# Two attention-mLSTM layers with MLPs, then latent and gated linear attention

A Trainium2 kernel in Tile, and a series of changes to it. Each change is traced through the code, then its result is given.

`first_block` runs two layers: each normalises the tokens, then computes dilated attention and an mLSTM over 512 tokens, joins them through gates and ends with an MLP; `mla` and `gla` follow. Most products with weights run on the tensor engine as three float32r matmuls on high and low parts made by `split`, and PSUM results are read out by the scalar and vector engines. Many of the weights arrive by DMA through `stream`, in the order in which its `ahead` list was filled. `attention` and `mlstm` are Python generators whose steps are interleaved, so the order of their yields fixes the code order of their tiles. Tiles of one tag share that pool's slots, and generated semaphore waits order each read after its write and each reuse of a slot after its last read.

## The inputs

The reference program's inputs, by name, type and shape:

~~~text
x: float32 [1, 512, 1024]
positions: int32 [1, 512]
norm_mix_w: float32 [2, 1024]
w_in: float32 [2, 1024, 5640]
b_in: float32 [2, 5640]
conv_w: float32 [2, 4, 1024]
conv_b: float32 [2, 1024]
mlstm_norm_w: float32 [2, 512]
w_proj_att: float32 [2, 512, 1024]
w_proj_mlstm: float32 [2, 512, 1024]
w_out: float32 [2, 1024, 1024]
norm_mlp_w: float32 [2, 1024]
w_ff1: float32 [2, 1024, 4096]
w_ff2: float32 [2, 4096, 1024]
final_norm_w: float32 [1024]
c_2: float32 [1, 1024]
ctx_2: float32 [1, 256, 1024]
c_ctx_2: float32 [1024]
ada_w_2: float32 [2, 1024, 3072]
ada_b_2: float32 [2, 3072]
norm_g_2: float32 [2, 1024]
final_g_2: float32 [1024]
mla_w_in_2: float32 [1, 1024, 1696]
mla_q_norm_2: float32 [1, 384]
mla_w_uq_2: float32 [1, 384, 1536]
mla_kv_norm_2: float32 [1, 256]
mla_w_ukv_2: float32 [1, 256, 2048]
mla_w_out_2: float32 [1, 1024, 1024]
gla_w_in_2: float32 [1, 1024, 3104]
gla_w_gf_2: float32 [1, 16, 512]
gla_b_gf_2: float32 [1, 512]
gla_w_gb_2: float32 [1, 16, 512]
gla_b_gb_2: float32 [1, 512]
gla_o_norm_2: float32 [1, 256]
gla_w_out_2: float32 [1, 1024, 1024]
gqa_w_in_2: float32 [0, 1024, 2560]
gqa_q_norm_2: float32 [0, 64]
gqa_k_norm_2: float32 [0, 64]
gqa_w_out_2: float32 [0, 1024, 1024]
ssd_w_in_2: float32 [0, 1024, 5184]
ssd_conv_w_2: float32 [0, 5, 3072]
ssd_conv_b_2: float32 [0, 3072]
ssd_dt_bias_f_2: float32 [0, 32]
ssd_dt_bias_b_2: float32 [0, 32]
ssd_a_log_f_2: float32 [0, 32]
ssd_a_log_b_2: float32 [0, 32]
ssd_d_2: float32 [0, 32]
ssd_norm_2: float32 [0, 2048]
ssd_w_out_2: float32 [0, 2048, 1024]
~~~

## The kernel

This version passes the check below. Parts that the changes do not touch are left out, as marked.

~~~python
import itertools
import math
from contextlib import ExitStack
import numpy as np
import concourse.bass as bass
import concourse.tile as tile
from concourse import mybir
F32 = mybir.dt.float32
F32R = mybir.dt.float32r
I32 = mybir.dt.int32
U32 = mybir.dt.uint32
AF = mybir.ActivationFunctionType
OP = mybir.AluOpType
AX = mybir.AxisListType
PSUM = bass.MemoryType.PSUM
D = 1024
S = 512
EPS = 1e-6
NEG = -1.0e30
C_AQ, C_AK, C_AV, C_MQ, C_MK, C_MV, C_MO = (512 * i for i in range(7))
C_MI = 3584
C_GA, C_GB = 3592, 4616
WARM = 14
QUARTERS = ((0, 0), (0, 1), (1, 1), (1, 0))
def _tall(w, c0, n=128):
    k = w.shape[0] // 128
    return w[:, c0:c0 + n].reshape(k, 128, n).transpose(1, 0, 2).reshape(128, k * n)
def _wide(w, k0, c0, n=512):
    return w[k0 * 128:(k0 + 2) * 128, c0:c0 + n].reshape(2, 128, n).transpose(1, 0, 2).reshape(128, 2 * n)
def _cols(v):
    return v.reshape(-1, 128).T
# ... lines 32 to 49 left out
def pack_quarters(a, l):
    w = a["w_ff2"][l][0:3072].reshape(3, 2, 4, 128, 2, 512).transpose(0, 1, 4, 3, 2, 5)
    return np.stack([w[:, i, j] for i, j in QUARTERS], axis=1).reshape(12, 128, 2048)
def pack_cols(a, l):
    b = a["b_in"][l]
    cw = a["conv_w"][l].reshape(4, 8, 128).transpose(2, 0, 1).reshape(128, 32)
    return np.ascontiguousarray(np.concatenate([
        _cols(b[C_MQ:C_MV]), cw, _cols(a["conv_b"][l]), _cols(b[C_MO:C_MI]),
        _cols(b[C_GA:C_GB]), _cols(b[C_GB:]), _cols(a["mlstm_norm_w"][l]),
        np.pad(b[C_MI:C_GA], (0, 120))[:, None]], axis=1))
def pack_mla(a):
    w, uq, ukv, wo = (a[f"mla_{n}_2"][0] for n in ("w_in", "w_uq", "w_ukv", "w_out"))
    def halves(r):
        return r.reshape(r.shape[:-1] + (2, 2, 8)).swapaxes(-3, -2).reshape(r.shape)
# ... lines 64 to 79 left out
def pack_gla(a):
    w, wo = a["gla_w_in_2"][0], a["gla_w_out_2"][0]
    k, q = ([_tall(w, c + 128 * h) for h in range(4)] for c in (512, 0))
    v, gate = ([[_wide(w, 2 * i, c + 512 * b) for i in range(4)] for b in range(2)] for c in (1024, 2048))
    o = [[_wide(wo, 4 * kh + k, 512 * ch) for ch in range(2) for k in (0, 2)] for kh in range(2)]
    u = [_tall(np.tile(w[:, 3072:3104], (1, 4)), 0)] + k + q + v[0] + v[1]
    return _units(u + gate[0] + gate[1] + o[0] + o[1])
def _units(u):
    m = np.zeros((len(u), 128, 1024), np.float32)
    for i, x in enumerate(u):
        m[i, :, :x.shape[1]] = x
    return m
def pack_gates(a):
    g = np.zeros((32, 2, 512), np.float32)
    g[16:32, 0] = a["gla_w_gb_2"][0]
    g[0:16, 1] = a["gla_w_gf_2"][0]
    return np.tile(g.reshape(32, 1024), (4, 1))
def constants():
    i = np.arange(128)
    c = {"ident": np.eye(128, dtype=np.float32)}
    dist = i[:, None, None] - i[None, None, :] + 128 * np.array([3, 2, 1, 0])[None, :, None]
    n = ((dist >= 0) & (dist <= 128)).astype(int) + ((dist >= 0) & (dist % 4 == 0)) + ((dist >= 0) & (dist % 16 == 0))
# ... lines 102 to 119 left out
    c["inv"] = np.tile(inv.astype(np.float32), (128, 1))
    return c
def layout(a):
# ... lines 123 to 128 left out
    m["x"] = a["x"].reshape(S, D)
    m["first_w"] = np.ascontiguousarray(_cols(a["norm_mix_w"][0]))
    m["pos"] = np.ascontiguousarray(a["positions"].reshape(4, 128).T)
    for k in ("b_in", "norm_mix_w", "norm_mlp_w"):
        m[k] = a[k]
    m["mla"], m["gla"], m["gla_g"] = pack_mla(a), pack_gla(a), pack_gates(a)
# ... lines 135 to 147 left out
def f32(ap):
    return ap.bitcast(F32)
class Prog:
    def __init__(self, tc, A, ctx):
# ... lines 152 to 154 left out
        self.res.tile([128, 56], F32, name="pad")
# ... lines 156 to 158 left out
        self.mhalf = self.const.tile([128, 4], F32, name="mhalf")
        self.nc.gpsimd.memset(self.mhalf, -0.5)
        two = self.const.tile([128, 2], F32, name="zero")
# ... lines 162 to 164 left out
    def pool(self, name, bufs, stack=None, **kw):
        return (stack or self.ctx).enter_context(self.tc.tile_pool(name=name, bufs=bufs, reuse_waits="tile", **kw))
    def load(self, pool, key, shape, name, dtype=F32, ap=None, **kw):
        t = pool.tile(shape, dtype, name=name, **kw)
        self.nc.sync.dma_start(t, self.A[key] if ap is None else ap)
        return t
    def rows(self, pool, ap, n, name, **kw):
        t = pool.tile([128, n], F32, name=name, **kw)
        self.nc.sync.dma_start(t, bass.AP(tensor=ap.tensor, offset=ap.offset, ap=[[0, 128], [1, n]]))
        return t
    def psum(self, st, **banks):
        self.ps = {k: (self.pool("ps" + k, n, st, space=PSUM), 512 * b) for k, (n, b) in banks.items()}
    def bank(self, k):
        pool, n = self.ps[k]
        return pool.tile([128, n], F32, name=k)
    def bankA(self):
        return self.bank("A")
    def bankS(self):
        return self.bank("S")
    def bankT(self):
        return self.bank("T")
    def bankO(self):
        return self.bank("O")
    def bankB(self):
        return self.bank("B")
    def split(self, hi, lo, src, scale=None):
        nc = self.nc
        if scale is None:
            nc.scalar.activation(hi, src, AF.Copy)
            nc.vector.tensor_tensor(lo, src, f32(hi), op=OP.subtract)
        else:
            nc.scalar.activation(hi, src, AF.Copy, scale=scale)
            nc.vector.scalar_tensor_tensor(lo, src, scale, f32(hi), op0=OP.mult, op1=OP.subtract)
    def stream(self, key):
# ... lines 199 to 201 left out
        def fetch(n=1024, raw=None):
            raw = self.raw.tile([128, 1024], F32, name="raw") if raw is None else raw
            self.nc.sync.dma_start(raw[:, 0:n], units[state["i"]][:, 0:n])
            state["i"] += 1
            ahead.append(raw)
        def nxt(n=1024):
            if not ahead:
                fetch(n)
            raw = ahead.pop(0)
            w = self.spl.tile([128, 2, 1024], F32R, name="spl")
            self.split(w[:, 0, 0:n], w[:, 1, 0:n], raw[:, 0:n])
            return w
        nxt.state, nxt.fetch = state, fetch
        return nxt
    def mm3(self, ps, lh, ll, rh, rl, start, stop, **more):
        mm = self.nc.tensor.matmul
        mm(ps, lh, rh, start=start, stop=False, **more)
        mm(ps, lh, rl, start=False, stop=False, **more)
        mm(ps, ll, rh, start=False, stop=stop, **more)
    def rstd(self, ssq, n, name="rstd"):
        nc = self.nc
        w = ssq.shape[1]
        ms = self.sm.tile([128, w], F32, name="ms")
        nc.vector.tensor_scalar(ms, ssq, 1.0 / n, EPS, op0=OP.mult, op1=OP.add)
        r = self.sm.tile([128, w], F32, name=name)
        nc.gpsimd.tensor_tensor(r, ms, self.mhalf[:, 0:w], op=OP.pow)
        return r
def rms(P, dst, x, row, junk):
    ssq = P.sm.tile([128, 1], F32, name="ssq")
    P.nc.scalar.activation(junk, x, AF.Square, accum_out=ssq)
    r = P.rstd(ssq, D)
    P.nc.vector.scalar_tensor_tensor(dst, x, r, row, op0=OP.mult, op1=OP.mult)
def act_of(tiles):
    return lambda k: (tiles[k // 4][:, 0, k % 4], tiles[k // 4][:, 1, k % 4])
def cut(a):
    return lambda t, k: tuple(v[:, t * 128:(t + 1) * 128] for v in a(k))
def trig_tables(P, ck, one):
# ... lines 239 to 241 left out
    posf = one.tile([128, 4], F32, name="posf")
    nc.vector.tensor_copy(posf, pos)
    ang = one.tile([128, 2, 4, 8], F32, name="ang")
# ... lines 245 to 249 left out
    rn = one.tile([128, 2, 4, 8], F32, name="rn")
# ... lines 251 to 259 left out
    trig = ck.tile([128, 2, 4, 8], F32, name="trig")
    nc.scalar.activation(trig, ang, AF.Sin)
    return tuple(trig[:, i][:, :, None, :].to_broadcast([128, 4, 8, 8]) for i in range(2))
def first_block(P, xs, pool):
# ... lines 264 to 268 left out
    for l in range(2):
        mixing = ExitStack()
        rest = P.pool("big", 1, mixing)
        tmp, one, pp = (P.pool(n, k, mixing) for n, k in (("tmp", 2), ("one", 1), ("pp", 3)))
        def big(i, dtype=F32R):
            return (pool if i < 3 else rest).tile([128, 2, 4, 512], dtype, name="big", tag=f"big{i}")
        W = P.stream(f"wl{l}")
        first = []
        if l == 0:
            def load_x(t):
                nc.sync.dma_start(xs[t], A["x"][t * 128:(t + 1) * 128])
            load_x(0)
            P.ident = P.load(P.const, "k_ident", [128, 128], "ident")
            norm = FirstNorm(P, xs, one, tmp, big)
            land = big(3, F32).rearrange("p a k n -> p (a k n)").rearrange("p (i n) -> p i n", i=4)
            load_x(1)
            for i in (0, 1):
                W.fetch(raw=land[:, i])
            for i in (2, 3):
                W.fetch(raw=land[:, i])
            for t in (2, 3):
                load_x(t)
            nil = tmp.tile([128, 512], F32R, name="nil", tag="yf")
            nc.vector.tensor_copy(nil, P.zero.to_broadcast([128, 512]))
# ... lines 293 to 295 left out
            for t in range(4):
                norm(t)()
                if t == 0:
                    first += [W() for _ in range(4)]
# ... lines 300 to 303 left out
            pair_r = ck.tile([128, 4], F32R, name="pair_r")
            nc.scalar.activation(pair_r, pair[:, 0:4], AF.Copy)
        act = act_of(norm.dst)
        still = cut(act)
        cl = P.load(tmp, f"cl{l}", [128, 73], "cl")
        b_qk, cw, cb = cl[:, 0:8], cl[:, 8:40], cl[:, 40:48]
        hb = tmp.tile([128, 24], F32, name="hb")
        nc.vector.tensor_scalar(hb, cl[:, 48:72], 0.5, None, op0=OP.mult)
        hb_mo, hb_ga, hb_gb, h_nw = hb[:, 0:4], hb[:, 4:12], hb[:, 12:20], hb[:, 20:24]
        def wide_z(c, evac):
            b = P.rows(one, A["b_in"][l][c:c + 512], 512, "bias")
            us = first[:] or [W() for _ in range(4)]
            first.clear()
            for t in range(4):
                ps = P.bankA()
                wide_acc(P, ps, us, still, t, 8)
                evac(t, ps, b)
                yield
        def tall(ps, w, a, ks, n0=0, n1=512, off=0):
            u = w.rearrange("p s (k n) -> p s k n", n=128)
            for i, k in enumerate(ks):
                hi, lo = a(k)
                P.mm3(ps[:, n0:n1], u[:, 0, off + i], u[:, 1, off + i], hi[:, n0:n1], lo[:, n0:n1],
                      i == 0, i == len(ks) - 1)
        qk = big(2, F32)
        av = vp.tile([128, 4, 512], F32, name="av", tag="av")
        for i, (c, dst) in enumerate(((C_AQ, qk[:, 0]), (C_AK, qk[:, 1]), (C_AV, av))):
# ... lines 331 to 333 left out
            if i < 2:
                z = dst.rearrange("p t (h d) -> p t h d", d=64)
                t1, t2 = z[:, :, :, 0:8], z[:, :, :, 8:16]
                ro = one.tile([128, 4, 4, 8, 8], F32, name="ro", tag="q4")
# ... lines 338 to 343 left out
        graw = one.tile([128, 64], F32, name="graw")
        nc.sync.dma_start(graw, A[f"wg{l}"])
        gw = one.tile([128, 2, 8, 8], F32R, name="gw")
        P.split(gw[:, 0], gw[:, 1], graw.rearrange("p (k n) -> p k n", n=8))
        psg = P.bankA()
        for k in range(8):
            hi, lo = act(k)
            P.mm3(psg[0:8], gw[:, 0, k], gw[:, 1, k], hi, lo, k == 0, k == 7)
        spread8 = P.load(one, "k_spread", [8, 2, 128], "spread8", tag="som")
        spread_r = one.tile([8, 2, 128], F32R, name="spread_r", tag="Mb")
        nc.scalar.activation(spread_r, spread8, AF.Copy)
        gz = one.tile([8, 512], F32, name="gz", tag="Mr")
        nc.scalar.activation(gz, psg[0:8], AF.Identity, bias=cl[0:8, 72:73])
        gs = tmp.tile([8, 2, 512], F32R, name="gs", tag="qm")
        P.split(gs[:, 0], gs[:, 1], gz)
        psr = [P.bankT() for _ in range(2)]
        for a in range(2):
            for i in range(2):
                nc.tensor.matmul(psr[a], spread_r[:, a], gs[:, i], start=(i == 0), stop=(i == 1))
        sp = one.tile([128, 512], F32, name="sp", tag="Mb")
        nc.scalar.activation(sp, psr[1], AF.Abs)
        nc.scalar.activation(sp, sp, AF.Exp, scale=-1.0)
        nc.scalar.activation(sp, sp, AF.Ln, bias=1.0)
        nc.vector.scalar_tensor_tensor(sp, psr[1], 0.0, sp, op0=OP.min, op1=OP.subtract)
        ar = one.tile([128, 2, 512], F32, name="ar", tag="q4")
        zb = P.zero.to_broadcast([128, 512])
        nc.vector.tensor_tensor_scan(ar[:, 1], sp, zb, 0.0, op0=OP.add, op1=OP.add)
        nc.vector.tensor_tensor(ar[:, 0], psr[0], ar[:, 1], op=OP.subtract)
        Mr = one.tile([128, 512], F32, name="Mr", tag="Mb")
        nc.vector.tensor_tensor_scan(Mr, ar[:, 0], zb, 0.0, op0=OP.max, op1=OP.max)
        nc.vector.scalar_tensor_tensor(ar[:, 1], ar[:, 1], -1.0, Mr, op0=OP.mult, op1=OP.subtract)
        Mh = tmp.tile([128, 512], F32R, name="Mh", tag="yf")
        nc.scalar.activation(Mh, Mr, AF.Copy)
        Ms = one.tile([128, 512], F32R, name="Ms", tag="Mr")
        nc.vector.scalar_tensor_tensor(Ms, f32(Mh), pair[:, 4:5], Mr, op0=OP.mult, op1=OP.add)
        psc = [P.bankT() for _ in range(2)]
        for a in range(2):
            for t in range(4):
                nc.tensor.transpose(psc[a][:, t * 128:(t + 1) * 128], ar[:, a, t * 128:(t + 1) * 128], P.ident)
        pcv = [p.rearrange("p (t h r) -> p t h r", t=4, r=32) for p in psc]
        aT = one.tile([128, 4, 4], F32, name="aT")
        nc.vector.tensor_copy(aT, pcv[0][:, :, :, 0])
        eT = one.tile([128, 4, 4], F32, name="eT")
        nc.scalar.activation(eT, pcv[1][:, :, :, 0], AF.Exp)
        mv = vp.tile([128, 4, 4, 129], F32, name="mv", tag="mv")
        nc.gpsimd.memset(mv[:, :, :, 128], 1.0)
        def put_mv(t, ps, b):
            nc.vector.tensor_tensor(mv[:, t, :, 0:128], ps.rearrange("p (h n) -> p h n", h=4),
                                    b.rearrange("p (h n) -> p h n", h=4), op=OP.add)
        yaT = big(3)
        ybT = big(4)
        def softmax(hp, t, qT, kT):
            n, w = (t + 1) * 128, max(256, (t + 1) * 128)
# ... lines 397 to 402 left out
            for pss in banks:
                p = pp.tile([128, 512], F32, name="p")
                mx = P.sm.tile([128, 1], F32, name="mx")
                nc.vector.tensor_tensor_reduce(p[:, 0:n], pss[:, 0:n], dil[:, 512 - n:512], -1.0, -NEG, OP.add, OP.min, mx)
                sl = P.sm.tile([128, 1], F32, name="sl")
                nc.scalar.activation(p[:, 0:n], p[:, 0:n], AF.Exp, scale=-1.0, bias=mx, accum_out=sl)
                nc.vector.reciprocal(sl, sl)
                nc.vector.tensor_scalar(p[:, 0:n], p[:, 0:n], sl, None, op0=OP.mult)
                ps.append(p)
            return ps
        def weigh(hp, t, ps):
# ... lines 414 to 416 left out
            if t == 0:
                weigh.pts = [tmp.tile([128, 10, 128], F32, name="pt", tag="pt", bufs=3) for _ in range(2)]
            at = (0, 4, 7, 9)
            for p, pt in zip(ps, weigh.pts):
                psp = P.bankT()
                for k in range(t + 1):
                    nc.tensor.transpose(psp[:, k * 128:(k + 1) * 128], p[:, k * 128:(k + 1) * 128], P.ident)
                for k0, k1 in ((0, min(t + 1, 2)), (2, t + 1)):
                    if k1 > k0:
# ... lines 426 to 436 left out
            if t == 3:
                P.split(yaT[:, 0, hp], yaT[:, 1, hp], weigh.o)
        def attention():
            before = None
            for hp in range(4):
                parts = []
                for i, (name, tag, scale) in enumerate((("qT", "q4", 0.125), ("kT", "k4", None))):
                    pq = P.bankT()
                    for t in range(4):
                        nc.tensor.transpose(pq[:, t * 128:(t + 1) * 128], qk[:, i, t, hp * 128:(hp + 1) * 128], P.ident)
                    parts.append(one.tile([128, 2, 512], F32R, name=name, tag=tag))
                    P.split(parts[i][:, 0], parts[i][:, 1], pq, scale=scale)
                for t in range(4):
                    now = (hp, t, softmax(hp, t, *parts))
                    if before:
                        weigh(*before)
                    before = now
                    yield
            weigh(*before)
        qk_scale = 0.25 * 128 ** -0.5
        def mlstm():
            yield from wide_z(C_MV, put_mv)
            for h in range(4):
                psM = P.bankA()
                nc.tensor.matmul(psM, pair_r[:, h:h + 1].to_broadcast([128, 128]), Ms, start=True, stop=True)
                Mb = one.tile([128, 4, 128], F32, name="Mb", tag="Mb")
                nc.scalar.activation(Mb, psM.rearrange("p (t n) -> p t n", t=4), AF.Copy)
                Md = tmp.tile([128, 4, 128], F32, name="Md", tag="yf")
                nc.vector.tensor_tensor(Md, psM.rearrange("p (t n) -> p t n", t=4),
                                        anti[:, None, :].to_broadcast([128, 4, 128]), op=OP.add)
                wd = P.sm.tile([128, 5], F32, name="wd")
                nc.vector.tensor_tensor(wd[:, 0:3], aT[:, 0:3, h], Mb[:, 0:3, 127], op=OP.subtract)
                nc.vector.tensor_tensor(wd[:, 3:5], Mb[:, 0:2, 127], Mb[:, 1:3, 127], op=OP.subtract)
                nc.scalar.activation(wd, wd, AF.Exp)
                qs = tmp.tile([128, 3, 128], F32, name="qs", bufs=1)
                for t in range(3):
                    nc.scalar.activation(qs[:, t], Mb[:, t + 1], AF.Exp, scale=-1.0, bias=Mb[:, t, 127:128])
                for t in range(4):
                    nc.scalar.activation(Md[:, t], Md[:, t], AF.Exp, scale=-1.0, bias=aT[:, t, h:h + 1])
                mqk = tmp.tile([128, 2, 512], F32, name="mqk", tag="qm")
                for i in range(2):
                    c = 4 * i + h
                    ps = P.bankA()
                    tall(ps, W(), act, range(8))
                    u = tmp.tile([128, 515], F32, name="u", tag="u")
                    nc.gpsimd.memset(u[:, 0:3], 0.0)
                    nc.scalar.activation(u[:, 3:515], ps, AF.Identity, bias=b_qk[:, c:c + 1])
                    y = mqk[:, i]
# ... lines 485 to 494 left out
                som = one.tile([128, 512], F32, name="som")
                nc.scalar.activation(som, ps, AF.Tanh, scale=0.5, bias=hb_mo[:, h:h + 1])
                nc.vector.tensor_scalar(som, som, 1.0, h_nw[:, h:h + 1], op0=OP.add, op1=OP.mult)
                yield
                pss = P.bankS().rearrange("p (t n) -> p t n", t=4)
# ... lines 500 to 502 left out
                nc.vector.scalar_tensor_tensor(Md, pss, qk_scale, Md, op0=OP.mult, op1=OP.mult)
                pst = P.bankT()
                kC = tmp.tile([128, 3, 129], F32, name="kC", bufs=1)
                for t in range(3):
                    nc.tensor.transpose(pst[:, t * 128:(t + 1) * 128], mk[:, t * 128:(t + 1) * 128], P.ident)
                for t in range(3):
                    nc.scalar.activation(kC[:, t, 0:128], pst[:, t * 128:(t + 1) * 128], AF.Copy, scale=wd[:, t:t + 1])
                nc.vector.scalar_tensor_tensor(qs, qs, qk_scale, mq[:, 128:512].rearrange("p (t n) -> p t n", t=3),
                                               op0=OP.mult, op1=OP.mult)
                yield
                psc = P.bankS()[:, 0:387].rearrange("p (t n) -> p t n", t=3)
                for t in range(3):
                    nc.tensor.matmul(psc[:, t], kC[:, t, 0:128], mv[:, t, h], start=True, stop=True)
                nc.scalar.activation(kC[:, 0], psc[:, 0], AF.Copy)
                for t in (1, 2):
                    nc.vector.scalar_tensor_tensor(kC[:, t], kC[:, t - 1], wd[:, 2 + t:3 + t], psc[:, t],
                                                   op0=OP.mult, op1=OP.add)
                yield
                hn = tmp.tile([128, 4, 128], F32, name="hn", tag="yf")
                for t2 in (0, 2):
# ... lines 523 to 528 left out
                    rd = P.sm.tile([128, 2], F32, name="rd")
                    nc.scalar.activation(rd, ps[:, :, 128], AF.Abs)
                    nc.vector.tensor_tensor(rd, rd, eT[:, t2:t2 + 2, h], op=OP.max)
                    nc.vector.reciprocal(rd, rd)
                    ssq = P.sm.tile([128, 2], F32, name="ssq4")
                    for i in range(2):
                        nc.scalar.activation(hn[:, t2 + i], ps[:, i, 0:128], AF.Square, scale=rd[:, i:i + 1],
                                             accum_out=ssq[:, i:i + 1])
                    r = P.rstd(ssq, 128, "rstd4")
                    nc.vector.tensor_tensor(rd, rd, r, op=OP.mult)
                    nc.vector.tensor_tensor(hn[:, t2:t2 + 2], ps[:, :, 0:128], rd[:, :, None].to_broadcast([128, 2, 128]),
                                            op=OP.mult)
                    yield
                pst = P.bankT()
                for t in range(4):
                    nc.tensor.transpose(pst[:, t * 128:(t + 1) * 128], hn[:, t], P.ident)
                y = tmp.tile([128, 512], F32, name="yf", tag="yf")
                nc.vector.tensor_tensor(y, pst, som, op=OP.mult)
                P.split(ybT[:, 0, h], ybT[:, 1, h], y)
        steps = attention()
        for i, _ in enumerate(mlstm()):
            if i % 3:
                next(steps, None)
        for _ in steps:
            pass
        ya, yb = act_of([yaT]), act_of([ybT])
        for kh in range(2):
            mx_T = big(2)
            for j in range(4 * kh, 4 * kh + 4):
                tg = []
                for b in (hb_ga, hb_gb):
                    ps = P.bankA()
                    tall(ps, W(), act, range(8))
                    g = (tmp.tile([128, 512], F32, name="tg", tag="pt", bufs=3) if j % 2 else
                         pp.tile([128, 512], F32, name="tg", tag="p"))
# ... lines 564 to 571 left out
                nc.vector.tensor_tensor(tg[0], tg[0], tg[1], op=OP.add)
                P.split(mx_T[:, 0, j % 4], mx_T[:, 1, j % 4], tg[0])
            if kh:
                norm = Norm(P, xs, A["norm_mlp_w"][l], one, tmp, big)
            add_wide(P, W, cut(act_of([mx_T])), xs, 0.5, norm if kh else None)
        mixing.close()
        mod.start(l, vp)
        act2 = act_of(norm.dst)
        after = ExitStack()
        parts = P.pool("parts", 3, after)
# ... lines 582 to 584 left out
        def features(c):
            f = fs[c] = big(2, F32) if c % 2 == 0 else hid.tile([128, 2, 4, 512], F32, name="hidden")
# ... lines 587 to 611 left out
        for j in range(2):
            if j == 0 and l == 1:
                H = Tokens(*(big(i) for i in (2, 0, 1)))
# ... lines 615 to 619 left out
            if j == 1:
                if l == 0:
                    norm = done = Norm(P, xs, A["norm_mix_w"][1], one, tmp, big)
                else:
                    enter.scale(0)
                    enter.before = P.rows(one, A["final_norm_w"][0], 1024, "frow", tag="k4")
                    def done(t):
                        return enter(t, xs[t])
# ... lines 628 to 632 left out
class Norm:
    def __init__(self, P, xs, w, one, tmp, big):
        self.wbc = P.rows(one, w, 1024, "wbc", tag="k4")
        self.dst = [big(i) for i in range(2)]
        self.P, self.xs, self.tmp = P, xs, tmp
    def __call__(self, t):
        P = self.P
        xn = self.tmp.tile([128, 1024], F32, name="xn", tag="qm")
        rms(P, xn, self.xs[t], self.wbc, xn)
        def later():
            for g in range(2):
                ps = P.bankT()
                for k in range(4):
                    P.nc.tensor.transpose(ps[:, k * 128:(k + 1) * 128], xn[:, (4 * g + k) * 128:(4 * g + k + 1) * 128],
                                          P.ident)
                o = slice(t * 128, (t + 1) * 128)
                P.split(self.dst[g][:, 0, :, o], self.dst[g][:, 1, :, o], ps.rearrange("p (k n) -> p k n", k=4))
        return later
class FirstNorm:
    def __init__(self, P, xs, one, tmp, big):
        self.col = P.load(one, "first_w", [128, 8], "first_w")
        self.dst = [big(i) for i in range(2)]
        self.P, self.xs, self.tmp = P, xs, tmp
    def __call__(self, t):
        P, nc = self.P, self.P.nc
        xn = self.tmp.tile([128, 1024], F32, name="xn", tag="qm")
        ssq = P.sm.tile([128, 1], F32, name="ssq")
        nc.scalar.activation(xn, self.xs[t], AF.Square, accum_out=ssq)
        r = P.rstd(ssq, D)
        nc.vector.tensor_scalar(xn, self.xs[t], r, None, op0=OP.mult)
        def later():
            o = slice(t * 128, (t + 1) * 128)
            for g in range(2):
                ps = P.bankT()
                for k in range(4):
                    v, c = ps[:, k * 128:(k + 1) * 128], 4 * g + k
                    nc.tensor.transpose(v, xn[:, c * 128:(c + 1) * 128], P.ident)
                for k in range(4):
                    v, c = ps[:, k * 128:(k + 1) * 128], 4 * g + k
                    P.split(self.dst[g][:, 0, k, o], self.dst[g][:, 1, k, o], v, scale=self.col[:, c:c + 1])
        return later
def add_wide(P, W, a, xs, scale, done=None):
    def evac(ch, t, ps):
        xv = xs[t][:, ch * 512:(ch + 1) * 512]
        P.nc.vector.scalar_tensor_tensor(xv, ps, scale, xv, op0=OP.mult, op1=OP.add)
    halves(P, W, a, range(4), evac, done)
def halves(P, W, still, tiles, evac, done=None):
    us, later = {}, []
    order = [(ch, t) for ch in range(2) for t in tiles]
    for ch, t in [(ch, t) for t in tiles for ch in range(2)] if done else order:
# ... lines 683 to 685 left out
        wide_acc(P, ps, us[ch], still, t, 4)
        if later:
            later.pop(0)()
        evac(ch, t, ps)
        if done and ch:
            later += [lambda: None] * 2 + [done(t)]
    for f in later:
        f()
def alternate(*parts):
    parts = list(parts)
    while parts:
        parts = [p for p in parts if next(p, parts) is not parts]
def both(*parts):
    parts = list(parts)
    while parts:
        for p in list(parts):
            if next(p, parts) is parts:
                parts.remove(p)
            else:
                yield
def wide_acc(P, ps, us, still, t, nk):
    for k in range(nk):
        u = us[k // 2].rearrange("p s (k n) -> p s k n", k=2)
        P.mm3(ps, *still(t, k), u[:, 0, k % 2], u[:, 1, k % 2], k == 0, k == nk - 1)
class Seven:
    def __init__(self, P, xs, units, parts, quarter, tmp):
        self.P, self.xs, self.units, self.parts, self.quarter, self.tmp = P, xs, units, parts, quarter, tmp
        self.n = 0
        self.X, self.Y = [P.bankS(), P.bankS()], [P.bankS(), P.bankO()]
    @staticmethod
    def of(f, i, j):
        return f[:, j, :, 256 * i:256 * i + 256]
    def part(self, src, pool=None, tag="part"):
        u = (pool or self.parts).tile([128, 2, 4, 256], F32R, name="part", tag=tag)
        self.P.split(u[:, 0], u[:, 1], src)
        return u
    @staticmethod
    def cut(u, t, k):
        return u[:, 0, k, t * 128:(t + 1) * 128], u[:, 1, k, t * 128:(t + 1) * 128]
    def product(self, ps, a, b, start, to):
        P, nc = self.P, self.P.nc
        u, ws = self.part(a), []
        for i in range(2):
            w = P.spl.tile([128, 2, 1024], F32R, name="spl")
            P.split(w[:, 0], w[:, 1], b[:, i * 1024:(i + 1) * 1024])
            ws.append(w.rearrange("p s (k n) -> p s k n", k=2))
        for t in range(2):
# ... lines 733 to 738 left out
    def place(self):
        self.n += 1
        return f"quarter{self.n % 4}"
    def chunk(self, c, f):
# ... lines 743 to 745 left out
        for i in (0, 2, 1, 3):
            q[i] = self.quarter.tile([128, 2048], F32, name="quarter", tag=self.place())
# ... lines 748 to 751 left out
        def add(b, i):
            nc.gpsimd.dma_start(b, units[i], accum_op=OP.add)
        def total(x, y, op):
            v = self.tmp.tile([128, 4, 256], F32, name="total", tag="qm")
            nc.vector.tensor_tensor(v, x, y, op=op)
            return v
# ... lines 758 to 778 left out
class Modulation:
    def __init__(self, P):
        nc, A = P.nc, P.A
        self.P = P
        sb = P.const
        self.ab = P.load(sb, "ada_b", [128, 2, 24], "ada_b")
        self.m = [sb.tile([128, 24, 2], F32, name=f"mod{i}") for i in range(2)]
    def start(self, i, pool):
        P, nc = self.P, self.P.nc
        self.cond = pool.tile([128, 2, 1024], F32, name="cond", tag="mv")
        ap = P.A["cvec"]
        nc.scalar.dma_start(self.cond, bass.AP(tensor=ap.tensor, offset=ap.offset, ap=[[0, 128], [1024, 2], [1, 1024]]))
        self.w = pool.tile([128, 2, 1024], F32, name="ada", tag="av")
        nc.scalar.activation(self.w, self.cond, AF.Tanh, scale=0.5)
        nc.vector.scalar_tensor_tensor(self.cond, self.w, 1.0, self.cond, op0=OP.add, op1=OP.mult)
        self.acc = pool.tile([128, 24, 3], F32, name="acc")
        for g in range(2):
            self.fetch(i, g)
    def fetch(self, i, g):
        self.P.nc.scalar.dma_start(self.w[:, g % 2], self.P.A[f"ada{i}"][g])
    def use(self, i, g, pool, tag):
        nc, w = self.P.nc, self.w[:, g % 2]
        junk = pool.tile([128, 512], F32, name="junk", tag=tag)
# ... lines 802 to 814 left out
def spread(P, dst, cols):
    nc = P.nc
    for g in range(2):
        ps = P.bankT()
        for k in range(4):
            nc.tensor.transpose(ps[:, k * 128:(k + 1) * 128], cols[:, 4 * g + k:4 * g + k + 1].to_broadcast([128, 128]), P.ident)
        nc.scalar.activation(dst[:, g * 512:(g + 1) * 512], ps, AF.Copy)
class Tokens:
    def __init__(self, c, x0, x1):
        self.c, self.x = c.rearrange("p a b n -> p (a b n)").rearrange("p (a b n) -> p a b n", a=2, b=8), (x0, x1)
    def put(self, P, xn, t, shift):
        nc = P.nc
        o = slice(t % 4 * 128, (t % 4 + 1) * 128)
        for g in range(2):
            ps = P.bankT()
            for k in range(4):
                nc.tensor.transpose(ps[:, k * 128:(k + 1) * 128], xn[:, (4 * g + k) * 128:(4 * g + k + 1) * 128], P.ident)
            d = self.c[:, :, 4 * g:4 * g + 4] if t > 3 else self.x[g]
            for k in range(4):
# ... lines 834 to 836 left out
    def all(self, k, ctx):
        v = self.c[:, :, k] if ctx else self.x[k // 4][:, :, k % 4]
        return v[:, 0], v[:, 1]
    def still(self, t, k):
        return tuple(v[:, t % 4 * 128:(t % 4 + 1) * 128] for v in self.all(k, t > 3))
def wide(P, us, still, nk, n, tiles, evac, bank=None):
    later = None
    for t in tiles:
        ps = (bank or P.bankA)()
        for k in range(nk):
            hi, lo = still(t, k)
            u = us[k // 2][:, :, 0:2 * n].rearrange("p s (k n) -> p s k n", n=n)
            P.mm3(ps[:, 0:n], hi, lo, u[:, 0, k % 2], u[:, 1, k % 2], k == 0, k == nk - 1)
        if later:
            later()
        later = evac(t, ps[:, 0:n])
    if later:
        later()
class Entry:
    def __init__(self, P, H, mod, norm_g, pool, tag, work, work_tag):
        self.P, self.H, self.mod = P, H, mod
        self.gcol = P.load(pool, None, [128, 8], "gcol", ap=norm_g)
        self.pool, self.tag, self.work, self.work_tag = pool, tag, work, work_tag
        self.row, self.shift, self.before = {}, {}, None
    def scale(self, c):
        row = self.row[c] = self.pool.tile([128, 1024], F32, name="row", tag=self.tag)
        col = self.P.sm.tile([128, 8], F32, name="acol")
        P, nc = self.P, self.P.nc
        nc.vector.scalar_tensor_tensor(col, self.mod[:, 8:16, c], 1.0, self.gcol, op0=OP.add, op1=OP.mult)
        spread(P, row, col)
        self.shift[c] = lambda k: self.mod[:, k, c:c + 1]
    def __call__(self, t, x):
        P, c = self.P, int(t > 3)
        xn = self.work.tile([128, 1024], F32, name="xn", tag=self.work_tag)
        if self.before is not None:
            rms(P, x, x, self.before, xn)
        rms(P, xn, x, self.row[c], xn)
        return lambda: self.H.put(P, xn, t, self.shift[c])
def gate_row(P, g, mod, c):
    col = P.sm.tile([128, 8], F32, name="acol")
    P.nc.vector.tensor_scalar(col, mod[:, 16:24, c], 0.5, None, op0=OP.mult)
    spread(P, g, col)
def rotate(P, pool, v, tab):
# ... lines 880 to 882 left out
    ro = pool.tile([128, 4, 2, 8], F32, name="ro")
# ... lines 884 to 887 left out
TILES = (4, 5, 0, 1, 2, 3)
PARTS = ((1, 512, 256), (0, 0, 512))
def mla(P, xs, mod, H, before, keep):
    nc, A = P.nc, P.A
    right = P.pool("mr", 1, keep, side="right")
    cqT = right.tile([128, 2, 3, 768], F32R, name="cqT", tag="cq")
    ckT = right.tile([128, 2, 2, 768], F32R, name="ckT", tag="ck")
    sgp = P.pool("ms", 8, keep, side="right")
    sg = [sgp.tile([128, 768], F32, name="sg") for _ in range(8)]
    W = P.stream("mla")
# ... lines 898 to 900 left out
    kr = ck.tile([128, 256], F32, name="kr")
    nc.gpsimd.memset(kr[:, 0:64], 0.0)
    rope = P.load(ck, "k_grid", [128, 4, 2, 2, 8], "grid")
    with ExitStack() as s1:
# ... lines 905 to 908 left out
        def low_rank(n, row, dst):
            def evac(t, ps):
                z = tmp.tile([128, 384], F32, name="lr")
                ssq = P.sm.tile([128, 1], F32, name="ssq")
# ... lines 913 to 915 left out
                if n == 256:
                    v = kr[:, 64 + 32 * t:96 + 32 * t]
                    nc.vector.tensor_copy(v, ps[:, 256:288])
                    if t < 4:
                        rotate(P, tmp, v, rope[:, t])
                def later():
                    pt = P.bankT()
                    for k in range(n // 128):
                        nc.tensor.transpose(pt[:, k * 128:(k + 1) * 128], z[:, k * 128:(k + 1) * 128], P.ident)
                    o = slice(t * 128, (t + 1) * 128)
                    P.split(dst[:, 0, :, o], dst[:, 1, :, o], pt[:, 0:n].rearrange("p (k n) -> p k n", n=128))
                return later
            return evac
        us = [W(768) for _ in range(4)]
# ... lines 930 to 942 left out
    with st as s2:
        P.psum(s2, S=(2, 2), T=(3, 1), O=(1, 1))
        kp, pp, one, qp = (P.pool(*x, s2) for x in (("m2k", 3), ("m2p", 3), ("m2o", 1), ("m2q", 4)))
        kTs = [one.tile([96, 2, 768], F32R, name=f"kT{i}") for i in (2, 3, 0, 1)]
        kTs = kTs[2:] + kTs[:2]
        tab = one.tile([128, 512], F32, name="tab")
        nc.sync.dma_start(tab, A["k_gridT"])
        V = [vp.tile([128, 1024], F32, name="V") for _ in range(6)]
        banks = itertools.cycle((P.bankS, P.bankT, P.bankS))
        def bank():
            return next(banks)()
        for c, o, n in PARTS:
            pt = P.bankT()
            for t in range(n // 128):
                c0 = 32 * (o // 128 + t)
# ... lines 958 to 962 left out
        def prepare(hp, bank=P.bankT):
# ... lines 964 to 968 left out
            qTs[hp] = [qp.tile([96, 2, 768], F32R, name="qT") for _ in range(2)]
# ... lines 970 to 978 left out
            def query(i, o, n):
                ps = bank()[:, 0:n]
                for k in range(3):
                    P.mm3(ps[:, 0:n], qw[:, 0, i, k], qw[:, 1, i, k], cqT[:, 0, k, o:o + n], cqT[:, 1, k, o:o + n],
                          k == 0, k == 2)
                return ps
            if even:
                prepare.rot = P.spl.tile([128, 2, 1024], F32R, name="rot", tag="spl")
                for c, o, n in PARTS:
                    ps = query(1, o, n)
                    if not c:
                        x1, x2, cos, sin = ps[0:64], ps[64:128], tab[0:64], tab[64:128]
                        u = P.raw.tile([128, 1024], F32, name="turn", tag="raw") if hp else pp.tile([128, 768], F32, name="p")
# ... lines 992 to 1014 left out
                    def put_v(t, ps):
                        nc.scalar.activation(V[t][:, b * 512:(b + 1) * 512], ps, AF.Copy)
# ... lines 1017 to 1020 left out
        def softmax(hp, c, t0):
            two, m, c0 = (2, 256, 512) if c else (1, 768, 0)
            ps = []
            for i in range(2):
# ... lines 1025 to 1031 left out
                mx = P.sm.tile([128, 2], F32, name="mx")
                nc.vector.tensor_reduce(mx[:, 0:two], pss[:, 0:two * m].rearrange("p (t n) -> p t n", t=two),
                                        AX.X, OP.max, negate=True)
                p = pp.tile([128, 768], F32, name="p")
                sl = P.sm.tile([128, 2], F32, name="sl")
# ... lines 1037 to 1045 left out
        def weigh(hp, c, t0, ps):
# ... lines 1047 to 1050 left out
            for p in ps:
                pt = kp.tile([128, 768], F32, name="pt")
# ... lines 1053 to 1086 left out
    hi = right.tile([128, 6, 768], F32R, name="hi", tag="cq")
    hi = [hi[:, j] for j in range(6)] + [vp.tile([128, 768], F32R, name="hi", tag="V") for _ in range(2)]
    lo = [(sgp if hp else vp).tile([128, 768], F32R, name="lo", tag="sg" if hp else "V") for hp in range(8)]
    cs = right.tile([128, 2, 1024], F32, name="cs", tag="ck")
    def finish(done):
# ... lines 1092 to 1094 left out
        G = {}
        for c in (1, 0):
            G[c] = vp.tile([128, 1024], F32, name="G", tag="V")
            gate_row(P, G[c], mod, c)
        def place(t):
            return xs[t] if t < 4 else cs[:, t - 4]
        def evac(ch, t, ps):
            c = slice(ch * 512, (ch + 1) * 512)
            y = vp.tile([128, 512], F32, name="y", tag="V")
            nc.vector.tensor_tensor(y, ps, G[int(t > 3)][:, c], op=OP.mult)
            nc.vector.tensor_tensor(place(t)[:, c], place(t)[:, c], y, op=OP.add)
# ... lines 1106 to 1109 left out
def view(ap, offset, *dims):
    return bass.AP(tensor=ap.tensor, offset=ap.offset + offset, ap=[list(ap.ap[0])] + [list(d) for d in dims])
def gla(P, xs, finish, keep, mod, out):
# ... lines 1113 to 1116 left out
    def bank():
        return P.bank(next(banks))
    left = P.pool("gl", 1, st)
    H = Tokens(*(left.tile([128, 2, 4, 512], F32R, name=n, tag=n) for n in ("sg", "hx0", "hx1")))
# ... lines 1121 to 1127 left out
    W = P.stream("gla")
# ... lines 1129 to 1132 left out
    gwr = right.tile([128, 1792], F32R, name="gwr", tag="s0")
    gw, rT = gwr[:, 0:1024], gwr[:, 1024:1792]
    qk = [right.tile([128, 3, 512], F32, name=f"qk{h}") for h in range(4)]
    kc = [accp.tile([128, 2, 256], F32, name="kc", tag="acc") for _ in range(2)]
    def tall(w, c, n):
        u = w.rearrange("p s (k n) -> p s k n", k=8)
        ps = P.bankA()[:, 0:n]
        for k in range(8):
            P.mm3(ps, u[:, 0, k], u[:, 1, k], *H.all(k, c), k == 0, k == 7)
        return ps
    def put_r(w, c, o, n):
        ps = tall(w, c, n)
        nc.scalar.activation(rT[:, o:o + n], ps, AF.Copy)
        nc.vector.tensor_tensor(rT[64:128, o:o + n], ps[64:128], f32(rT[64:128, o:o + n]), op=OP.subtract)
    def put_k(h, w, c, o, n):
        ps = tall(w, c, n)
        nc.scalar.activation(kc[h // 2][:, h % 2] if c else qk[h][:, 2], ps, AF.Copy)
    def put_q(h):
        nc.scalar.activation(qk[h][:, 1], tall(W(), 0, 512), AF.Copy, scale=128 ** -0.5)
# ... lines 1152 to 1163 left out
    eg = [right.tile([128, 2, 512], F32, name=f"eg{h}") for h in range(4)]
    ex = right.tile([128, 8, 512], F32, name="ex", tag="vx")
    gc = right.tile([128, 8, 256], F32, name="gc", tag="kd")
    ec = right.tile([128, 8, 256], F32, name="ec", tag="vc")
# ... lines 1168 to 1179 left out
    unit = P.sm.tile([128, 1], F32, name="unit")
# ... lines 1181 to 1189 left out
    mask = left.tile([128, 7, 128], mybir.dt.uint8, name="mask")
    nc.vector.tensor_copy(mask, mask_f)
    vx = right.tile([128, 4, 1024], F32, name="vx")
    gate, S0s = {}, []
    def of_ctx():
        nc.vector.tensor_tensor(gc, gc, ec, op=OP.subtract)
        pc = right.tile([128, 8, 256], F32, name="pc", tag="vc")
# ... lines 1197 to 1199 left out
        last = left.tile([128, 4], F32, name="last")
        nc.vector.tensor_scalar(last, pc[:, 4:8, 255], 1.0 / 16, None, op0=OP.mult)
        kd = right.tile([128, 2, 4, 256], F32, name="kdec", tag="s0")
# ... lines 1203 to 1206 left out
        kdT = right.tile([128, 2, 4, 2, 128], F32, name="kdT", tag="kd")
# ... lines 1208 to 1216 left out
    def dense():
        for b in range(2):
            us = [first.pop(0) if first else W() for _ in range(4)]
            for t in TILES[2:] + TILES[:2]:
                if b == 0 and t == 4:
                    kdT = of_ctx()
                    vc = right.tile([128, 2, 1024], F32, name="vc")
                    S0 = right.tile([128, 2, 4, 256], F32, name="S0", tag="s0")
# ... lines 1225 to 1235 left out
        sg = gate[0] = left.tile([128, 4, 1024], F32, name="sg")
# ... lines 1237 to 1240 left out
                def put(t, ps):
                    nc.scalar.activation(v, ps, AF.Tanh, scale=0.5)
                    nc.vector.scalar_tensor_tensor(v, v, 1.0, ps, op0=OP.add, op1=OP.mult)
# ... lines 1244 to 1246 left out
    def levels(h):
        q, k = qk[h][:, 1], qk[h][:, 2]
        acc = accp.tile([128, 4, 128], F32, name="acc")
        kb = kbp.tile([128, 512], F32, name="kb")
        T = kap.tile([128, 512], F32, name="T")
# ... lines 1252 to 1262 left out
        for lv in range(7):
            m = 1 << lv
            n = 512 // m
            if lv:
                ka = kap.tile([128, 512], F32, name="ka")
# ... lines 1268 to 1284 left out
            else:
                nxt = P.sm.tile([128, 2, 4], F32, name="tot")
# ... lines 1287 to 1291 left out
    def tail(h):
        acc, kb, tot = held[h]
        kt = right.tile([128, 2, 3, 128], F32, name="kt", tag="kd")
        S = right.tile([128, 2, 3, 256], F32, name="S", tag="vc")
# ... lines 1296 to 1318 left out
        on = right.tile([128, 4, 256], F32, name="on", tag=f"eg{h}")
        ssq = P.sm.tile([128, 4], F32, name="ssq4")
# ... lines 1321 to 1329 left out
    def output(kh):
        sg = gate[0]
        if kh == 0:
            output.G = right.tile([128, 1024], F32, name="G", tag="qk0")
            gate_row(P, output.G, mod, 0)
        G = output.G
        oT = left.tile([128, 2, 4, 512], F32R, name="oT", tag=f"hx{kh}")
# ... lines 1337 to 1348 left out
        for ch, t in [(ch, t) for t in range(4) for ch in range(2)] if kh else order:
# ... lines 1350 to 1356 left out
            if kh:
                if not ch:
                    sq = right.tile([128, 1024], F32, name="sq", tag=f"qk{2 + t % 2}")
                ssq = P.sm.tile([128, 1], F32, name="ssq")
                nc.scalar.activation(sq[:, c], xs[t][:, c], AF.Square, accum_out=ssq)
                ms = P.sm.tile([128, 1], F32, name="ms")
                nc.vector.scalar_tensor_tensor(ms, ssq, 1.0 / D, part if ch else P.eps, op0=OP.mult, op1=OP.add)
                part = ms
                if ch:
                    r = P.sm.tile([128, 1], F32, name="rstd")
# ... lines 1367 to 1382 left out
def program(tc, A, out):
    with ExitStack() as ctx:
        P = Prog(tc, A, ctx)
        xs = [P.res.tile([128, 1024], F32, name=f"x{t}") for t in range(4)]
        before, keep = ExitStack(), ExitStack()
        H, mod = first_block(P, xs, P.pool("hx", 1, before))
        finish = mla(P, xs, mod.m[0], H, before, keep)
        gla(P, xs, finish, keep, mod.m[1], out)
_OUT = (1, 512, 1024)
def kernel(**inputs):
# ... lines 1393 to 1396 left out
    A = {k: nc.dram_tensor(f"in_{k}", v.shape, mybir.dt.from_np(v.dtype), kind="ExternalInput").ap()
         for k, v in arrays.items()}
    out = nc.dram_tensor("out_0", _OUT, F32, kind="ExternalOutput").ap()
# ... lines 1400 to 1404 left out
~~~

## The check

Each version is built for the chip and then run in the instruction-level simulator with its race detector on. The run must end, and the outputs must be finite and agree with the reference within bounds. A version can fail by a data race (a PSUM bank conflict among them), a semaphore race, a deadlock, NaN or inf, wrong values, a read of memory that it has not written, or a refusal by the build. The simulator fills memory that was never written with NaN and refuses most reads of bytes that still belong to an earlier tile. Tile gives a tile its slot at its first write; tiles of one tag take their slots in the order in which the code first writes them, while other ready work may be reordered; a deadlock over slots is found when the kernel is built.

## Change 1, to the kernel above

This one passes the check and is taken as given; some later changes start from it.

~~~diff
--- before.py
+++ after.py
@@ -456,6 +456,7 @@
         qk_scale = 0.25 * 128 ** -0.5
         def mlstm():
             yield from wide_z(C_MV, put_mv)
+            later = None
             for h in range(4):
                 psM = P.bankA()
                 nc.tensor.matmul(psM, pair_r[:, h:h + 1].to_broadcast([128, 128]), Ms, start=True, stop=True)
@@ -478,6 +479,9 @@
                     c = 4 * i + h
                     ps = P.bankA()
                     tall(ps, W(), act, range(8))
+                    if later:
+                        later()
+                        later = None
                     u = tmp.tile([128, 515], F32, name="u", tag="u")
                     nc.gpsimd.memset(u[:, 0:3], 0.0)
                     nc.scalar.activation(u[:, 3:515], ps, AF.Identity, bias=b_qk[:, c:c + 1])
~~~

## Change 2, to the kernel above

~~~diff
--- before.py
+++ after.py
@@ -279,11 +279,11 @@
                 nc.sync.dma_start(xs[t], A["x"][t * 128:(t + 1) * 128])
             load_x(0)
             P.ident = P.load(P.const, "k_ident", [128, 128], "ident")
-            norm = FirstNorm(P, xs, one, tmp, big)
+            norm = Norm(P, xs, A["norm_mix_w"][0], one, tmp, big)
             land = big(3, F32).rearrange("p a k n -> p (a k n)").rearrange("p (i n) -> p i n", i=4)
-            load_x(1)
             for i in (0, 1):
                 W.fetch(raw=land[:, i])
+            load_x(1)
             for i in (2, 3):
                 W.fetch(raw=land[:, i])
             for t in (2, 3):
~~~

The change builds the first layer's norm with `Norm` in place of `FirstNorm` and issues `load_x(1)` after the first two weight fetches. Two things are to be checked: whether `wbc` can hold the `k4` slot of `one` until its last read without blocking that tag's other tiles, and whether `xs[1]` is loaded before `norm(1)` reads it.

Pool `one` has 1 buffer per tag, and `P.rows(one, w, 1024, "wbc", tag="k4")` fills 4 KiB per partition. `kT` of `attention`, `[128, 2, 512]`, has the same size, and the `Norm` built when `kh` is 1 already uses this tag. The new `wbc` is last read by the `scalar_tensor_tensor` of `rms` in `norm(3)`, whose inputs are `xs[3]`, a statistic and `wbc`. `kT` comes from `qk`, which `wide_z` computes from `norm.dst`. The slot therefore passes from `wbc` to `kT` without a circle. `Norm` multiplies feature `c * 128 + p` by its weight before the transpose, `FirstNorm` after it; the weight is the same, and `later` writes both `dst` tiles for all four `t`.

The code order is now `load_x(0)`, fetches 0 and 1, `load_x(1)`, fetches 2 and 3, then loads 2 and 3, all ahead of `norm(t)()`. In `norm(1)` the Square activation and the `scalar_tensor_tensor` read `xs[1]`, and both follow the DMA that writes it, so a generated wait orders them. The fetches keep their order among themselves, so `ahead.pop(0)` returns the same units.

Verdict: it passes the check.

Result: the version passed the check.

## Change 3, to the kernel above

~~~diff
--- before.py
+++ after.py
@@ -456,6 +456,7 @@
         qk_scale = 0.25 * 128 ** -0.5
         def mlstm():
             yield from wide_z(C_MV, put_mv)
+            later = None
             for h in range(4):
                 psM = P.bankA()
                 nc.tensor.matmul(psM, pair_r[:, h:h + 1].to_broadcast([128, 128]), Ms, start=True, stop=True)
@@ -539,12 +540,14 @@
                     nc.vector.tensor_tensor(hn[:, t2:t2 + 2], ps[:, :, 0:128], rd[:, :, None].to_broadcast([128, 2, 128]),
                                             op=OP.mult)
                     yield
-                pst = P.bankT()
-                for t in range(4):
-                    nc.tensor.transpose(pst[:, t * 128:(t + 1) * 128], hn[:, t], P.ident)
-                y = tmp.tile([128, 512], F32, name="yf", tag="yf")
-                nc.vector.tensor_tensor(y, pst, som, op=OP.mult)
-                P.split(ybT[:, 0, h], ybT[:, 1, h], y)
+                def later(h=h, hn=hn, som=som):
+                    pst = P.bankT()
+                    for t in range(4):
+                        nc.tensor.transpose(pst[:, t * 128:(t + 1) * 128], hn[:, t], P.ident)
+                    y = tmp.tile([128, 512], F32, name="yf", tag="yf")
+                    nc.vector.tensor_tensor(y, pst, som, op=OP.mult)
+                    P.split(ybT[:, 0, h], ybT[:, 1, h], y)
+            later()
         steps = attention()
         for i, _ in enumerate(mlstm()):
             if i % 3:
~~~

The change wraps the closing transposes, the product with `som` and the split into `ybT` in a function `later`, defined in each pass of the head loop, and calls `later()` after that loop. Two things are to be checked: whether `hn` and `som` still hold their head's values when `later` runs, and whether all four heads of `ybT` are written before `yb` is read.

The defaults in `def later(h=h, hn=hn, som=som)` are bound when the definition executes, so the function left after the loop carries head 3's tiles. `som` has one slot in `one`, and `hn` takes one of the two `yf` slots of `tmp`. After head 3's definition no further head draws a `som` or a `yf` tile; the next `yf` tile is `y` inside `later`, first written after the transposes have read `hn`. Head 3's inputs are intact.

`later()` stands at the indent of `for h in range(4):`, so there are four definitions and one call. Each pass rebinds the name, and the functions of heads 0, 1 and 2 are dropped uncalled. `P.split(ybT[:, 0, h], ybT[:, 1, h], y)` therefore runs for `h` equal to 3 alone.

`ybT` is `[128, 2, 4, 512]`, so 3 of its 4 head blocks, 1536 columns in each half, have no writer. `yb = act_of([ybT])` hands out exactly those blocks for `k` 0 to 2, and no wait can supply them. The read meets unwritten memory in `ybT`.

Verdict: it reads memory that it has not written, or goes out of bounds.

Result: the version read memory that it had not written, or went out of bounds.

~~~text
RuntimeError: Attempt to read data for sbuf tensor big_781 (id: 91) accessed memory that's uninitialized
~~~

## Change 4, on top of change 1

~~~diff
--- before.py
+++ after.py
@@ -456,6 +456,15 @@
         qk_scale = 0.25 * 128 ** -0.5
         def mlstm():
             yield from wide_z(C_MV, put_mv)
+            psc = [P.bankT() for _ in range(2)]
+            for a in range(2):
+                for t in range(4):
+                    nc.tensor.transpose(psc[a][:, t * 128:(t + 1) * 128], ar[:, a, t * 128:(t + 1) * 128], P.ident)
+            pcv = [p.rearrange("p (t h r) -> p t h r", t=4, r=32) for p in psc]
+            aT = one.tile([128, 4, 4], F32, name="aT")
+            nc.vector.tensor_copy(aT, pcv[0][:, :, :, 0])
+            eT = one.tile([128, 4, 4], F32, name="eT")
+            nc.scalar.activation(eT, pcv[1][:, :, :, 0], AF.Exp)
             later = None
             for h in range(4):
                 psM = P.bankA()
@@ -543,12 +552,14 @@
                     nc.vector.tensor_tensor(hn[:, t2:t2 + 2], ps[:, :, 0:128], rd[:, :, None].to_broadcast([128, 2, 128]),
                                             op=OP.mult)
                     yield
-                pst = P.bankT()
-                for t in range(4):
-                    nc.tensor.transpose(pst[:, t * 128:(t + 1) * 128], hn[:, t], P.ident)
-                y = tmp.tile([128, 512], F32, name="yf", tag="yf")
-                nc.vector.tensor_tensor(y, pst, som, op=OP.mult)
-                P.split(ybT[:, 0, h], ybT[:, 1, h], y)
+                def later(h=h, hn=hn, som=som):
+                    pst = P.bankT()
+                    for t in range(4):
+                        nc.tensor.transpose(pst[:, t * 128:(t + 1) * 128], hn[:, t], P.ident)
+                    y = tmp.tile([128, 512], F32, name="yf", tag="yf")
+                    nc.vector.tensor_tensor(y, pst, som, op=OP.mult)
+                    P.split(ybT[:, 0, h], ybT[:, 1, h], y)
+            later()
         steps = attention()
         for i, _ in enumerate(mlstm()):
             if i % 3:
~~~

The change repeats the transposes of `ar` and the computation of `aT` and `eT` inside `mlstm` after `wide_z`, and defers each head's closing work through `later`. Two things are to be checked: whether `ar` can keep its `q4` slot until the repeated transposes without blocking `qT` in `attention`, and whether `hn` and `Md` leave a `yf` slot for `y` when `later` runs.

`ar` and `qT` both carry `tag="q4"` in `one`, which has 1 slot, and `ar` keeps it until the repeated transposes. `wide_z` yields at `i` 0 to 3, and `if i % 3` advances `attention` at 1 and 2, so two of its steps precede those transposes in the code. The first step writes `qT`; the second calls `weigh` for tile 0, which draws two `psp` tiles from `bankT`. The new `psc` tiles come behind them in the same tag.

Tiles of a tag are first written in code order, so `psc` waits until both `psp` are written. `psp` transposes `p`, which `softmax(hp, t, *parts)` makes from the scores of `qT` and `kT`. `qT` waits for the `q4` slot, `ar` holds it, and `ar` is released only after `psc` is written. The circle is closed.

For `yf`, with 2 slots, head h's `hn` and the next head's `Md` are live when `later` starts. The transposes end `hn`, and `y` is first written after them, so `y` takes that slot. The deadlock is over `q4`.

Verdict: it deadlocks.

Result: the version deadlocked.

~~~text
DeadlockException: Deadlock detected!
Tile cond_3500 (needed by I-3501, InstDMACopy from kernel.py::805) is waiting for a slot of tag 'mv' of pool 'vp' (bufs=1); all of that tag's slots are held by mv_778.
Tile qT_861 (needed by I-862, InstActivation from kernel.py::196) is waiting for a slot of tag 'q4' of pool 'one' (bufs=1); all of that tag's slots are held by ar_754.
Tile Mb_1368 (needed by I-1369, InstActivation from kernel.py::473) is waiting for a slot of tag 'Mb' (without tag= or offset=, a tile's tag is its name) of pool 'one' (bufs=1); all of that tag's slots are held by Mb_993.
Tile u_2166 (needed by I-2167, InstMemset from kernel.py::495) is waiting for a slot of tag 'u' (without tag= or offset=, a tile's tag is its name) of pool 'tmp' (bufs=2); all of that tag's slots are held by u_1812, u_1851.
[cut]
~~~

## Change 5, on top of change 1

~~~diff
--- before.py
+++ after.py
@@ -376,15 +376,6 @@
         nc.scalar.activation(Mh, Mr, AF.Copy)
         Ms = one.tile([128, 512], F32R, name="Ms", tag="Mr")
         nc.vector.scalar_tensor_tensor(Ms, f32(Mh), pair[:, 4:5], Mr, op0=OP.mult, op1=OP.add)
-        psc = [P.bankT() for _ in range(2)]
-        for a in range(2):
-            for t in range(4):
-                nc.tensor.transpose(psc[a][:, t * 128:(t + 1) * 128], ar[:, a, t * 128:(t + 1) * 128], P.ident)
-        pcv = [p.rearrange("p (t h r) -> p t h r", t=4, r=32) for p in psc]
-        aT = one.tile([128, 4, 4], F32, name="aT")
-        nc.vector.tensor_copy(aT, pcv[0][:, :, :, 0])
-        eT = one.tile([128, 4, 4], F32, name="eT")
-        nc.scalar.activation(eT, pcv[1][:, :, :, 0], AF.Exp)
         mv = vp.tile([128, 4, 4, 129], F32, name="mv", tag="mv")
         nc.gpsimd.memset(mv[:, :, :, 128], 1.0)
         def put_mv(t, ps, b):
@@ -456,6 +447,15 @@
         qk_scale = 0.25 * 128 ** -0.5
         def mlstm():
             yield from wide_z(C_MV, put_mv)
+            psc = [P.bankT() for _ in range(2)]
+            for a in range(2):
+                for t in range(4):
+                    nc.tensor.transpose(psc[a][:, t * 128:(t + 1) * 128], ar[:, a, t * 128:(t + 1) * 128], P.ident)
+            pcv = [p.rearrange("p (t h r) -> p t h r", t=4, r=32) for p in psc]
+            aT = one.tile([128, 4, 4], F32, name="aT")
+            nc.vector.tensor_copy(aT, pcv[0][:, :, :, 0])
+            eT = one.tile([128, 4, 4], F32, name="eT")
+            nc.scalar.activation(eT, pcv[1][:, :, :, 0], AF.Exp)
             later = None
             for h in range(4):
                 psM = P.bankA()
@@ -543,12 +543,14 @@
                     nc.vector.tensor_tensor(hn[:, t2:t2 + 2], ps[:, :, 0:128], rd[:, :, None].to_broadcast([128, 2, 128]),
                                             op=OP.mult)
                     yield
-                pst = P.bankT()
-                for t in range(4):
-                    nc.tensor.transpose(pst[:, t * 128:(t + 1) * 128], hn[:, t], P.ident)
-                y = tmp.tile([128, 512], F32, name="yf", tag="yf")
-                nc.vector.tensor_tensor(y, pst, som, op=OP.mult)
-                P.split(ybT[:, 0, h], ybT[:, 1, h], y)
+                def later(h=h, hn=hn, som=som):
+                    pst = P.bankT()
+                    for t in range(4):
+                        nc.tensor.transpose(pst[:, t * 128:(t + 1) * 128], hn[:, t], P.ident)
+                    y = tmp.tile([128, 512], F32, name="yf", tag="yf")
+                    nc.vector.tensor_tensor(y, pst, som, op=OP.mult)
+                    P.split(ybT[:, 0, h], ybT[:, 1, h], y)
+            later()
         steps = attention()
         for i, _ in enumerate(mlstm()):
             if i % 3:
~~~

The change moves the transposes of `ar` and the computation of `aT` and `eT` into `mlstm` after `wide_z`, and defers each head's closing work through `later`. Two things are to be checked: whether `som` stays intact until the deferred `later` has read it, and whether the `bankT` and `q4` tiles that `attention` writes during `wide_z` can get slots while `ar` awaits its transposes.

`som` has 1 slot in `one`. Head h's `later` is called after the first `tall` of head h+1, while head h+1's `som` is first written after both passes of that loop. Its write must wait for the slot until `tensor_tensor(y, pst, som, op=OP.mult)` has read the old tile, and that read needs nothing from the new one. Head 3's call follows the loop. `som` stays intact.

In the version it starts from, `ar` was transposed before `attention` began. Its only transposes now follow `wide_z`, whose four yields advance `attention` twice, at `i` 1 and 2. In code order the `bankT` tag therefore gets two `pq`, then, from `weigh` of tile 0, two `psp`, and behind these the two `psc`.

`q4` has 1 slot, and `ar` holds it. `qT` of head pair 0 needs it; the scores of `softmax` need `qT`; `p` needs the scores; `psp` needs `p`; `psc` may not be first written before `psp`; and `ar` is freed only by the transposes into `psc`. Every link waits on the one before it, and `qT` on the last, so `ar` never gives up the slot of `q4`.

Verdict: it deadlocks.

Result: the version deadlocked.

~~~text
DeadlockException: Deadlock detected!
Tile cond_3486 (needed by I-3487, InstDMACopy from kernel.py::796) is waiting for a slot of tag 'mv' of pool 'vp' (bufs=1); all of that tag's slots are held by mv_764.
Tile qT_847 (needed by I-848, InstActivation from kernel.py::196) is waiting for a slot of tag 'q4' of pool 'one' (bufs=1); all of that tag's slots are held by ar_754.
Tile Mb_1354 (needed by I-1355, InstActivation from kernel.py::464) is waiting for a slot of tag 'Mb' (without tag= or offset=, a tile's tag is its name) of pool 'one' (bufs=1); all of that tag's slots are held by Mb_979.
Tile u_2152 (needed by I-2153, InstMemset from kernel.py::486) is waiting for a slot of tag 'u' (without tag= or offset=, a tile's tag is its name) of pool 'tmp' (bufs=2); all of that tag's slots are held by u_1798, u_1837.
[cut]
~~~
